# Transformer block with four gated mixers and a gated feed-forward

A Trainium2 kernel in Tile, and a series of changes to it. Each change is traced through the code, then its result is given.

The kernel pushes 256 tokens of width 2048 through a normalisation modulated by `ada`, four mixers with gates and branch projections, an output projection with residual, and a gated feed-forward. Each `ada_tile` loads a weight tile and reduces it on the vector engine into one column of `ada`; the 48 columns for v = 2, 3, 4 wait in `todo` and are taken between other units. In the large projections, weights and activations are split into a float32r high and low part, and each product is three matmuls accumulating in a PSUM bank. The mixers are Python generators whose steps are issued between gate units and in the `until` calls, so their place in the code is set largely by the pacing constants. Tile tracks the reads and writes of every tile and derives all waits from the order of the code; slots of one tag are passed on in that order.

## The inputs

The reference program's inputs, by name, type and shape:

~~~text
x: float32 [1, 256, 2048]
c: float32 [1, 2048]
ada_w: float32 [1, 2048, 12288]
ada_b: float32 [1, 12288]
norm_g: float32 [1, 4, 2048]
w_in: float32 [1, 2048, 5656]
rel_bias: float32 [32, 4]
diff_lambda: float32 [1, 4, 64]
ml_conv: float32 [1, 4, 1024]
ml_gate_b: float32 [1, 2, 4]
gla_wa2: float32 [1, 16, 256]
gla_ba: float32 [1, 256]
s5_a_re: float32 [1, 32, 64]
s5_a_im: float32 [1, 32, 64]
s5_log_dt: float32 [1, 32]
s5_b_re: float32 [1, 32, 64, 16]
s5_b_im: float32 [1, 32, 64, 16]
s5_c_re: float32 [1, 32, 16, 64]
s5_c_im: float32 [1, 32, 16, 64]
s5_d: float32 [1, 32, 16]
s5_glu_w: float32 [1, 512, 512]
s5_glu_b: float32 [1, 512]
w_branch: float32 [1, 4, 512, 2048]
w_gate: float32 [1, 4, 2048, 2048]
b_gate: float32 [1, 4, 2048]
w_out: float32 [1, 2048, 2048]
ffn_w_in: float32 [1, 2048, 11264]
ffn_w_out: float32 [1, 5632, 2048]
~~~

## The kernel

This version passes the check below. Parts that the changes do not touch are left out, as marked.

~~~python
import math
from contextlib import ExitStack
import numpy as np
import concourse.bass as bass
import concourse.tile as tile
from concourse import mybir
from concourse._compat import with_exitstack
F32 = mybir.dt.float32
F32R = mybir.dt.float32r
I32 = mybir.dt.int32
AF = mybir.ActivationFunctionType
ALU = mybir.AluOpType
AX = mybir.AxisListType
PSUM = bass.MemoryType.PSUM
DRAM = bass.MemoryType.DRAM
P = 128
SEQ = 256
D = 2048
NK = D // P
HID = 5632
NJ = HID // P
EPS = 1e-6
LAM_INIT = 0.8 - 0.6 * math.exp(-0.3 * 0)
ROUNDS = (4, 4, 4, 4)
CH = 1024
NB = 4
NR = 3
NF4 = 15
NA = 4
NPRE = 1
AR = (0.5, 0.5, 0.5, 0.5)
AB = 1
NATIVE = ()
S5R = (0.67, 0.67, 0.67, 0.67)
NLEAD = 4
GROUPS = ("gl_r", "gl_v", "da_q", "da_k", "da_v", "s5_u", "ml_q", "ml_k", "ml_v", "ml_o", "gl_qk")
TOKEN_MAJOR = ("da_v", "ml_v", "ml_o", "gl_v", "gl_r")
NEG = -1.0e30
MAGIC = 12582912.0
TWO_PI = 2.0 * math.pi
PI_LO = 3.1415925
VP = {}
# ... lines 43 to 47 left out
VPW = _o
@with_exitstack
def trunk(ctx: ExitStack, tc: tile.TileContext, A: dict, out: bass.AP, dbg=None):
    nc = tc.nc
    ve, se, te, sy = nc.vector, nc.scalar, nc.tensor, nc.sync
    def tt(o, a, b, op):
        return ve.tensor_tensor(out=o, in0=a, in1=b, op=op)
    def ts(o, a, s1, s2, op0, op1=None):
        if op1 is None:
            return ve.tensor_scalar(out=o, in0=a, scalar1=s1, scalar2=None, op0=op0)
        return ve.tensor_scalar(out=o, in0=a, scalar1=s1, scalar2=s2, op0=op0, op1=op1)
    def stt(o, a, s, b, op0, op1, accum=None):
        return ve.scalar_tensor_tensor(out=o, in0=a, scalar=s, in1=b, op0=op0, op1=op1, accum_out=accum)
    def act(o, i, f, bias=None, scale=None, accum=None):
        kw = {}
        if bias is not None:
            kw["bias"] = bias
        if scale is not None:
            kw["scale"] = scale
        if accum is not None:
            kw["accum_out"] = accum
        return se.activation(out=o, in_=i, func=f, **kw)
    def mm(o, l, r, start, stop):
        return te.matmul(o, lhsT=l, rhs=r, start=start, stop=stop, skip_group_check=True)
    def tap(name, ap):
        if dbg is not None and name in dbg:
            sy.dma_start(dbg[name], ap)
    MUL, ADD, SUB, MAX, MIN = ALU.mult, ALU.add, ALU.subtract, ALU.max, ALU.min
    cp = ctx.enter_context(tc.tile_pool(name="cp", bufs=1))
    ring = ctx.enter_context(tc.tile_pool(name="ring", bufs=1))
    hxp = ctx.enter_context(tc.tile_pool(name="hxp", bufs=NK))
    pmm = ctx.enter_context(tc.tile_pool(name="pmm", bufs=4, space=PSUM))
    pmx = ctx.enter_context(tc.tile_pool(name="pmx", bufs=2, space=PSUM))
    ps5 = ctx.enter_context(tc.tile_pool(name="ps5", bufs=1, space=PSUM))
    def mmtile():
        return pmm.tile([P, 512], F32, name="mmt", tag="mmt")
    def mxtile():
        return pmx.tile([P, 512], F32, name="mxt", tag="mxt")
    early = [None]
    def load(src, ada=False):
        if ada and early[0] is not None:
            raw = early[0].tile([P, 2048], F32, name="raw0", tag="raw0", bufs=NA)
        else:
            raw = ring.tile([P, 2048], F32, name="raw", tag="raw", bufs=NR)
        w = src.shape[-1]
        sy.dma_start(raw[:, :w], src)
        return raw[:, :w]
    def split(raw, pool=None, nb=NB):
        pool = pool or ring
        parts = []
        for h in range(0, raw.shape[-1], CH):
            s = raw[:, h : min(h + CH, raw.shape[-1])]
            n = s.shape[-1]
            hi = pool.tile([P, CH], F32R, name="whi", tag="whi", bufs=nb)
            lo = pool.tile([P, CH], F32R, name="wlo", tag="wlo", bufs=nb)
            se.copy(hi[:, :n], s)
            tt(lo[:, :n], s, hi[:, :n].bitcast(F32), SUB)
            parts.append((hi, lo))
        def get(off, width):
            hi, lo = parts[off // CH]
            o = off % CH
            return hi[:, o : o + width], lo[:, o : o + width]
        return get
    def weights(src, pool=None, nb=NB):
        return split(load(src), pool, nb)
    cb = cp.tile([P, D], F32, name="cb")
    vp = cp.tile([P, VPW], F32, name="vp")
    ones = cp.tile([P, P], F32, name="ones")
    ve.memset(ones, 1.0)
    epst = cp.tile([P, 1], F32, name="epst")
    ve.memset(epst, EPS)
    def V(name):
        a, b = VP[name]
        return vp[:, a:b]
    mixers = ExitStack()
    f4 = mixers.enter_context(tc.tile_pool(name="f4", bufs=NF4))
    first = ExitStack()
    fp = first.enter_context(tc.tile_pool(name="fp", bufs=1))
    early[0] = fp
    def f4t(name):
        return f4.tile([P, 4, 256], F32, name=name, tag="f4")
    for q in range(2):
        t = f4t("crow").rearrange("p a b -> p (a b)")
        sy.dma_start(t[0:1, :], A["c_row"][:, q * 1024 : q * 1024 + 1024])
        for b in range(2):
            ps = mmtile()
# ... lines 134 to 136 left out
    ada = cp.tile([P, 96], F32, name="ada")
    def ada_tile(v, j):
        raw = load(A["ada"][v, j], ada=True)
        col = ada[:, v * 16 + j : v * 16 + j + 1]
        stt(raw, raw, 1.0, cb, MUL, MUL, accum=col)
        if v > 1 and j == 15:
            tt(ada[:, v * 16 : v * 16 + 16], ada[:, v * 16 : v * 16 + 16], vp[:, v * 16 : v * 16 + 16], ADD)
    for j in range(NPRE):
        ada_tile(0, j)
        ada_tile(1, j)
    sy.dma_start(vp, A["vp"])
    xq = []
    for q in range(4):
        t = f4t(f"xT{q}")
        sy.dma_start(t, A["xT"][:, 4 * q : 4 * q + 4, :])
        xq.append(t)
    pss = mxtile()
    for q in range(4):
        sq = f4t("sq")
        act(sq, xq[q], AF.Square)
        for k in range(4):
            mm(pss[:, :256], ones, sq[:, k, :], q == 0 and k == 0, q == 3 and k == 3)
    rb = fp.tile([P, 256], F32, name="rb")
    act(rb, pss[:, :256], AF.Sqrt, bias=epst, scale=1.0 / D)
    ve.reciprocal(out=rb, in_=rb)
    amul = cp.tile([P, 32], F32, name="amul")
    hx = []
    def chunks():
        for j in range(NK):
            for v in range(2):
                if j >= NPRE:
                    ada_tile(v, j)
                    yield
            x = xq[j // 4][:, j % 4, :]
            tt(ada[:, j : 32 : 16], ada[:, j : 32 : 16], vp[:, j : 32 : 16], ADD)
            t = hxp.tile([P, 512], F32R, name="hx", tag="hx")
            a = amul[:, j : j + 1]
            stt(a, ada[:, 16 + j : 17 + j], 1.0, vp[:, 96 + j : 97 + j], ADD, MUL)
            stt(x, x, a, rb, MUL, MUL)
            act(x, x, AF.Identity, bias=ada[:, j : j + 1])
            se.copy(t[:, 0:256], x)
            tt(t[:, 256:512], x, t[:, 0:256].bitcast(F32), SUB)
            hx.append(t)
            yield
    chunk_steps = chunks()
    def mm3(o, whl, xhl, start, stop):
        wh, wl = whl
        mm(o, wh, xhl[:, 0:256], start, False)
        mm(o, wh, xhl[:, 256:512], False, False)
        mm(o, wl, xhl[:, 0:256], False, stop)
    def mm3t(o, whl, xhl, tok, start, stop):
        wh, wl = whl
        xh = xhl[:, tok * P : tok * P + P]
        xl = xhl[:, 256 + tok * P : 256 + tok * P + P]
        mm(o, xh, wh, start, False)
        mm(o, xh, wl, False, False)
        mm(o, xl, wh, False, stop)
    proj = {}
    held = {"gl_r": [mxtile(), mxtile()],
            "gl_v": [ps5.tile([P, 512], F32, name="hs0", tag="ys"), ps5.tile([P, 512], F32, name="hs1", tag="bu")]}
    small = cp.tile([P, 256], F32, name="small")
    def group_mm(gname, banks, get, ks, f, l):
        for b in range(2):
            if gname in TOKEN_MAJOR:
                for i, (o, k) in enumerate(ks):
                    mm3t(banks[b], get(o * 512, 512), hx[k], b, f and i == 0, l and i == len(ks) - 1)
            else:
                for n in range(2):
                    for i, (o, k) in enumerate(ks):
                        mm3(banks[b][:, n * 256 : n * 256 + 256], get(o * 512 + (2 * b + n) * P, P),
                            hx[k], f and n == 0 and i == 0, l and i == len(ks) - 1)
    def group_out(gname, banks, first):
        if first:
            proj[gname] = f4t(gname)
        flat = proj[gname].rearrange("p a b -> p (a b)")
        for b in range(2):
            dst = flat[:, b * 512 : b * 512 + 512]
            if first:
                se.copy(dst, banks[b])
            else:
                tt(dst, banks[b], dst, ADD)
    def need(j):
        while len(hx) <= j:
            next(chunk_steps)
    k0 = 0
    for r, kr in enumerate(ROUNDS):
        last = r == len(ROUNDS) - 1
        ahead = 0 if last else 3 * ROUNDS[r + 1]
        rest = GROUPS
        if r == 0:
            lead, rest = GROUPS[:NLEAD], GROUPS[NLEAD:]
            lb = {g: held[g] if g in held else [mmtile(), mmtile()] for g in lead}
            for ka in range(0, kr, 2):
                kb = min(ka + 2, kr)
                need(kb - 1)
                for g, gname in enumerate(lead):
                    get = weights(A["w_in0"][g][:, ka * 512 : kb * 512])
                    group_mm(gname, lb[gname], get, [(k - ka, k) for k in range(ka, kb)], ka == 0, kb == kr)
            for gname in lead:
                if gname not in held:
                    group_out(gname, lb[gname], True)
        need(k0 + kr - 1)
        for i, gname in enumerate(rest):
            g = GROUPS.index(gname)
            gets = [weights(A[f"w_in{r}"][g][:, c : min(c + 2048, kr * 512)]) for c in range(0, kr * 512, 2048)]
            def get(off, width):
                return gets[off // 2048](off % 2048, width)
            keep = gname in held
            banks = held[gname] if keep else [mmtile(), mmtile()]
            group_mm(gname, banks, get, [(k, k0 + k) for k in range(kr)], r == 0 or not keep, True)
            if not keep or last:
                group_out(gname, banks, r == 0 or keep)
            for _ in range(ahead * (i + 1) // len(rest) - ahead * i // len(rest)):
                next(chunk_steps)
        get = weights(A[f"w_sm{r}"])
        bank = mmtile()
        for k in range(kr):
            mm3(bank[:, :256], get(k * P, P), hx[k0 + k], k == 0, k == kr - 1)
        if r == 0:
            se.copy(small, bank[:, :256])
        else:
            tt(small, bank[:, :256], small, ADD)
        k0 += kr
    for n in GROUPS:
        tap(n, proj[n])
    tap("small", small)
    tap("ada", ada)
    first.close()
    early[0] = None
    mt = mixers.enter_context(tc.tile_pool(name="mt", bufs=2, reuse_waits="tile"))
    def A1(shape, name):
        return mt.tile(shape, F32, name=name, tag="A1", bufs=6)
    def A2(shape, name):
        return mt.tile(shape, F32, name=name, tag="A2", bufs=5)
    ident = cp.tile([P, P], F32, name="ident")
    sy.dma_start(ident, A["ident"])
    tri = mt.tile([P, P], F32, name="tri", tag="tri", bufs=1)
    sy.dma_start(tri, A["tri"])
    biasT = f4t("biasT")
    nlam = mt.tile([P, 1], F32, name="nlam", tag="nlam", bufs=1)
    dpool = mixers.enter_context(tc.tile_pool(name="dpool", bufs=1, space=DRAM))
    otag = {}
    def otile(i, h):
        t = mt.tile([P, 256], F32, name=f"o{i}{h}", tag="o", bufs=8)
        otag[i, h] = t
        return t
    def put_o(i, src):
        for h in range(4):
            ps = mxtile()
            for tb in range(2):
                te.transpose(ps[:, tb * P : tb * P + P], src[:, tb, h * P : h * P + P], ident)
            se.copy(otile(i, h), ps[:, 0:256])
            yield
    def rms_scale(ss, n, c):
        act(ss, ss, AF.Sqrt, bias=epst[: ss.shape[0]], scale=1.0 / n)
        ve.reciprocal(out=ss, in_=ss)
        if c != 1.0:
            ts(ss, ss, c, None, MUL)
    def mixer_da():
        oh = A2([33, 384], "oh")
        sy.dma_start(oh, A["onehot"])
        rl = mt.tile([33, 4], F32, name="rl", tag="rl", bufs=1)
        sy.dma_start(rl, A["relb"])
        flip = A1([P, P], "flip")
        sy.dma_start(flip, A["flip"])
        dl = A1([P, 256], "dl")
        sy.dma_start(dl, A["dlam"].broadcast_to([P, 256]))
        ps = mxtile()
        mm(ps[:4, :384], rl, oh, True, True)
        srow = A2([4, 384], "srow")
        se.copy(srow, ps[:4, :384])
        sd = dpool.tile([4, 384], F32, name="sd")
        sy.dma_start(sd, srow)
        hank = f4t("hank")
        src = bass.AP(tensor=sd.tensor, offset=sd.offset, ap=[[1, P], [384, 4], [1, 256]])
        sy.dma_start(hank, src)
        yield
        for hp in range(2):
            ps = mxtile()
            for n in range(2):
                mm(ps[:, n * 256 : n * 256 + 256], flip, hank[:, 2 * hp + n, :], n == 0, True)
            se.copy(biasT[:, 2 * hp : 2 * hp + 2, :].rearrange("p a b -> p (a b)"), ps)
        dv = dl.rearrange("p (a b d) -> p a b d", a=2, b=2)
        pr = A1([P, 2, 64], "pr")
        tt(pr, dv[:, :, 0, :], dv[:, :, 1, :], MUL)
        d2 = mt.tile([P, 2], F32, name="d2", tag="d2", bufs=1)
# ... lines 323 to 331 left out
        ss = mt.tile([P, 8], F32, name="ssa", tag="ssa", bufs=1)
        for h in range(4):
            L = [A2([P, 384], "lg") for _ in range(2)]
            st = mt.tile([P, 12], F32, name="st", tag="st")
# ... lines 336 to 351 left out
            for tb in range(2):
                J = P * (tb + 1)
# ... lines 354 to 377 left out
    def log_sigmoid(z, e):
        act(e, z, AF.Abs)
        act(e, e, AF.Exp, scale=-1.0)
        act(e, e, AF.Ln, bias=1.0)
        stt(z, z, 0.0, e, MIN, SUB)
    def mixer_ml():
# ... lines 384 to 422 left out
        col = mt.tile([P, 16], F32, name="mcol", tag="mcol", bufs=1)
# ... lines 424 to 429 left out
        for hp in range(2):
# ... lines 431 to 433 left out
            M = A2([P, 4, P], "mM")
            tt(M, pb.rearrange("p (a b) -> p a b", b=P), trib, ADD)
            E = []
# ... lines 437 to 444 left out
            for n in range(2):
# ... lines 446 to 460 left out
                dn = mt.tile([P, 2], F32, name="mdn", tag="mdn")
# ... lines 462 to 469 left out
    def mixer_gl():
# ... lines 471 to 514 left out
        for li, L in enumerate((128, 64, 32, 16, 8, 4, 2, 1)):
            nb = 512 // (2 * L)
            E = A2([P, 512], "gE")
# ... lines 518 to 531 left out
        for tb in range(2):
# ... lines 533 to 538 left out
            ss = mt.tile([P, 4], F32, name="gss", tag="gss")
# ... lines 540 to 549 left out
    def mixer_s5():
        sp = mt.tile([P, 20, 16], F32, name="sp", tag="sp", bufs=1)
# ... lines 552 to 557 left out
        ts(k_, th, 1.0 / TWO_PI, MAGIC, MUL, ADD)
        ts(k_, k_, MAGIC, None, SUB)
        c1 = 6.28125
        c2 = float(np.array(int(np.float32(TWO_PI - c1).view(np.int32)) & ~0xFFF, np.int32).view(np.float32))
        c3 = TWO_PI - c1 - c2
        stt(r_, k_, -c1, th, MUL, ADD)
        stt(r_, k_, -c2, r_, MUL, ADD)
        stt(r_, k_, -c3, r_, MUL, ADD)
        ts(r_, r_, PI_LO, -PI_LO, MIN, MAX)
        act(si, r_, AF.Sin)
        act(t0, r_, AF.Abs)
        hp = mt.tile([P, 1], F32, name="hp", tag="hp", bufs=1)
# ... lines 570 to 572 left out
        ts(ph, r_, 1.0 / TWO_PI, 192.0, MUL, ADD)
        ts(ph, ph, 192.0, None, SUB)
        stt(pl, ph, -c1, r_, MUL, ADD)
        stt(pl, ph, -c2, pl, MUL, ADD)
        stt(pl, ph, -c3, pl, MUL, ADD)
        ts(pl, pl, 1.0 / TWO_PI, None, MUL)
        stt(nr, co, 1.0, mag, MUL, MUL)
        ts(nr, nr, -1.0, None, ADD)
        tt(ni, si, mag, MUL)
        tt(den, are, are, MUL)
# ... lines 583 to 590 left out
        tt(t0, nr, aim, MUL)
        tt(fi, fi, t0, SUB)
        tt(fi, fi, den, MUL)
        yield
        iota = mt.tile([P, 256], F32, name="iota", tag="iota", bufs=1)
        sy.dma_start(iota, A["iota"])
        u = proj["s5_u"]
        z = u
        def sbt(shape, name):
            return mt.tile(shape, F32, name=name, tag="sb", bufs=5)
        for n in range(4):
            bd = sbt([P, 2, 4, 32], "bd")
            sy.dma_start(bd, A["s5_b"][:, :, 4 * n : 4 * n + 4, :])
            cd = sbt([P, 2, 4, 32], "cd")
            sy.dma_start(cd, A["s5_c"][:, :, 4 * n : 4 * n + 4, :])
            ts(cd[:, 1], cd[:, 1], -1.0, None, MUL)
            frb = fr[:, 4 * n : 4 * n + 4].unsqueeze(2).broadcast_to([P, 4, 32])
            fib = fi[:, 4 * n : 4 * n + 4].unsqueeze(2).broadcast_to([P, 4, 32])
            ba = sbt([P, 2, 4, 32], "ba")
            bb = sbt([P, 2, 4, 32], "bb")
            for c in range(2):
                tt(ba[:, c], bd[:, c], frb, MUL)
                tt(bb[:, c], bd[:, 1 - c], fib, MUL)
            tt(ba[:, 0], ba[:, 0], bb[:, 0], SUB)
            tt(ba[:, 1], ba[:, 1], bb[:, 1], ADD)
            bbT = sbt([P, 2, P], "bbT")
            pb = ps5.tile([P, 2, 256], F32, name="bu", tag="bu")
            for c in range(2):
                te.transpose(pb[:, c, 0:P], ba[:, c].rearrange("p t f -> p (t f)"), ident)
            se.copy(bbT, pb[:, :, 0:P])
            yield
            ys = ps5.tile([P, 256], F32, name="ys", tag="ys")
            for ii in range(4):
                i = 4 * n + ii
                rows = slice(ii * 32, ii * 32 + 32)
                cs = mt.tile([P, 2, 256], F32, name="cs", tag="cs")
                fx = mt.tile([P, 256], F32, name="fx", tag="fx", bufs=1)
                ts(fx, iota, ph[:, i : i + 1], MAGIC, MUL, ADD)
                ts(fx, fx, MAGIC, None, SUB)
                stt(fx, iota, ph[:, i : i + 1], fx, MUL, SUB)
                stt(fx, iota, pl[:, i : i + 1], fx, MUL, ADD)
                ts(fx, fx, 0.5, -0.5, MIN, MAX)
                act(cs[:, 1], fx, AF.Sin, scale=2 * PI_LO)
                act(fx, fx, AF.Abs)
                act(cs[:, 0], fx, AF.Sin, bias=hp, scale=-2 * PI_LO)
                if i == 0:
                    tap("cs0", cs)
                bu = ps5.tile([P, 2, 256], F32, name="bu", tag="bu")
                for c in range(2):
                    mm(bu[:, c, :], bbT[rows, c, :], u[rows, n, :], c == 0, True)
                Cb = cs[:, 0:1, :].broadcast_to([P, 2, 256])
                Sb = cs[:, 1:2, :].broadcast_to([P, 2, 256])
                pc = mt.tile([P, 2, 256], F32, name="pc", tag="s5w", bufs=4)
                pq = mt.tile([P, 2, 256], F32, name="pq", tag="s5w", bufs=4)
                tt(pc, bu, Cb, MUL)
                tt(pq, bu, Sb, MUL)
                tt(pc[:, 0], pc[:, 0], pq[:, 1], ADD)
                tt(pc[:, 1], pc[:, 1], pq[:, 0], SUB)
                zz = mt.tile([P, 2, 256], F32, name="zz", tag="s5w", bufs=4)
                mg = mag[:, i : i + 1].broadcast_to([P, 256])
# ... lines 651 to 654 left out
                xc = mt.tile([P, 2, 256], F32, name="xc", tag="s5w", bufs=4)
                xs = mt.tile([P, 2, 256], F32, name="xs", tag="s5w", bufs=4)
                tt(xc, zz, Cb, MUL)
                tt(xs, zz, Sb, MUL)
                tt(xc[:, 0], xc[:, 0], xs[:, 1], SUB)
                tt(xc[:, 1], xc[:, 1], xs[:, 0], ADD)
                for c in range(2):
                    mm(ys[rows, :], cd[:, c, ii, :], xc[:, c, :], c == 0, c == 1)
                yield
            stt(z[:, n, :], u[:, n, :], V("s5_d")[:, n : n + 1], ys, MUL, ADD)
            tap(f"y{n}", z[:, n, :])
            act(z[:, n, :], z[:, n, :], AF.Gelu_apprx_tanh)
            yield
        gw = load(A["glu_w"])
        for n in range(4):
# ... lines 670 to 672 left out
            sg = mt.tile([P, 256], F32, name="sg", tag="fx", bufs=1)
            act(sg, pg[:, :256], AF.Sigmoid, bias=V("glu_b")[:, n : n + 1])
            tt(otile(3, n), sg, z[:, n, :], MUL)
            yield
    done = [0]
    adacc = [0]
    todo = [(v, j) for v in (2, 3, 4) for j in range(NK)]
    def take_ada(n):
        for _ in range(n):
            if todo:
                ada_tile(*todo.pop(0))
    sig = {}
    def gate_unit(i, n):
        if n % 4 == 0:
            sig[i, n // 4] = f4t(f"sig{i}{n // 4}")
        get = weights(A["w_gate"][i, n])
        if n % 2 == 0:
            gate_unit.bank = mmtile()
        bank = gate_unit.bank[:, (n % 2) * 256 : (n % 2) * 256 + 256]
        for k in range(NK):
            mm3(bank, get(k * P, P), hx[k], k == 0 and n % 2 == 0, k == NK - 1)
        act(sig[i, n // 4][:, n % 4, :], bank, AF.Identity, bias=V("b_gate")[:, i * 16 + n : i * 16 + n + 1])
        if n == NK - 1:
            for q in range(4):
                act(sig[i, q], sig[i, q], AF.Sigmoid)
    merged = []
    osplit = {}
    def branch_unit(i, ng):
        native = i in NATIVE
        if native:
            raw = load(A["w_branch"][i, ng])
        else:
            if ng == 0:
                for k in range(4):
                    tag, n = ("s5w", 4) if i == 3 else ("A2", 5)
                    t = mt.tile([P, 512], F32R, name="os", tag=tag, bufs=n)
                    se.copy(t[:, 0:256], otag[i, k])
                    tt(t[:, 256:512], otag[i, k], t[:, 0:256].bitcast(F32), SUB)
                    osplit[i, k] = t
            get = weights(A["w_branch"][i, ng])
        take_ada(AB)
        for b in range(2):
            bank = mmtile()
            for n in range(2):
                for k in range(4):
                    c = k * 512 + (2 * b + n) * P
                    o = bank[:, n * 256 : n * 256 + 256]
                    f = n == 0 and k == 0
                    if native:
                        mm(o, raw[:, c : c + P], otag[i, k], f, k == 3)
                    else:
                        mm3(o, get(c, P), osplit[i, k], f, k == 3)
            s = sig[i, ng].rearrange("p a b -> p (a b)")[:, b * 512 : b * 512 + 512]
            tt(s, bank, s, MUL)
            if i > 0:
                m = sig[0, ng].rearrange("p a b -> p (a b)")[:, b * 512 : b * 512 + 512]
                tt(m, m, s, ADD)
            if i == 3:
                for n in range(2):
                    t = hxp.tile([P, 512], F32R, name="mx", tag="hx")
                    merged.append(t)
                    mv = m[:, n * 256 : n * 256 + 256]
                    se.copy(t[:, 0:256], mv)
                    tt(t[:, 256:512], mv, t[:, 0:256].bitcast(F32), SUB)
    def chain(*gs):
        for g in gs:
            yield from g
    serial, s5 = chain(mixer_da(), mixer_ml(), mixer_gl()), mixer_s5()
    def drive(g, steps):
        for _ in range(steps):
            if next(g, "end") == "end":
                return
    def until(g, i):
        while (i, 3) not in otag:
            next(g)
    def gates(i):
        for n in range(NK):
            gate_unit(i, n)
            drive(serial, 3)
            done[0] += S5R[i]
            while done[0] >= 1:
                done[0] -= 1
                drive(s5, 1)
            adacc[0] += AR[i]
            while adacc[0] >= 1:
                adacc[0] -= 1
                take_ada(1)
    gates(0)
    gates(1)
    until(serial, 1)
    for i in range(2):
        for ng in range(4):
            branch_unit(i, ng)
    gates(2)
    until(serial, 2)
    for ng in range(4):
        branch_unit(2, ng)
    gates(3)
    until(s5, 3)
    for ng in range(4):
        branch_unit(3, ng)
    for i in range(4):
        tap(f"mg{i}", sig[0, i])
    mixers.close()
    late = ctx.enter_context(tc.tile_pool(name="late", bufs=1, reuse_waits="tile"))
    x1 = []
    for tok in range(2):
        t = late.tile([P, D], F32, name=f"x1_{tok}")
        sy.dma_start(t, A["x_tok"][tok])
        x1.append(t)
    rowd = ctx.enter_context(tc.tile_pool(name="rowd", bufs=2, space=DRAM))
    def gate_row(v, gidx):
        g = cp.tile([P, 16], F32, name=f"gcol{v}")
        tt(g, ada[:, v * 16 : v * 16 + 16], V("norm_g")[:, gidx * 16 : gidx * 16 + 16], MUL)
        ps = mxtile()
        te.transpose(ps[:16, :P], g, ident)
        gt = cp.tile([16, P], F32, name=f"grow{v}", tag="grow")
        se.copy(gt, ps[:16, :P])
        row = rowd.tile([16, P], F32, name=f"rowd{v}", tag="rowd")
        sy.dma_start(row, gt)
        return row.rearrange("a b -> (a b)").unsqueeze(0)
    hid_stack = ExitStack()
    mid = hid_stack.enter_context(tc.tile_pool(name="mid", bufs=1, reuse_waits="tile"))
    gm = mid.tile([P, D], F32, name="gm")
    sy.dma_start(gm, gate_row(2, 1).broadcast_to([P, D]))
    mixt = [mid.tile([P, D], F32, name=f"mixt{tok}") for tok in range(2)]
    def sqsum(src, dst):
        j = mid.tile([P, 512], F32, name="sqj", tag="sqj", bufs=1)
        act(j, src, AF.Square, accum=dst)
    def token_major(src, xhl, nkq, cg, out_fn, ahead=1, pool=None, nb=NB):
        banks = [mmtile(), mmtile()]
        kq = 0
        while kq < nkq:
            n = ahead if kq == nkq - ahead else 1
            gets = [weights(src[cg, kq + i], pool, nb) for i in range(n)]
            for tok in range(2):
                for i in range(n):
                    for k in range(4):
                        mm3t(banks[tok], gets[i](k * 512, 512), xhl[4 * (kq + i) + k], tok,
                             kq + i == 0 and k == 0, kq + i == nkq - 1 and k == 3)
                if kq + n == nkq:
                    out_fn(tok, banks[tok])
            kq += n
    st1 = [mid.tile([P, 12], F32, name=f"st1_{tok}") for tok in range(2)]
    h2 = []
    def second_norm(tok):
        st = st1[tok]
        ve.tensor_reduce(out=st[:, 4:5], in_=st[:, 0:4], axis=AX.X, op=ADD)
        rms_scale(st[:, 4:5], D, 1.0)
        for q in range(4):
            cs_ = slice(q * 512, q * 512 + 512)
            stt(x1[tok][:, cs_], mixt[tok][:, cs_], st[:, 4:5], x1[tok][:, cs_], MUL, ADD)
            act(mixt[tok][:, cs_], x1[tok][:, cs_], AF.Square, accum=st[:, 5 + q : 6 + q])
        ve.tensor_reduce(out=st[:, 9:10], in_=st[:, 5:9], axis=AX.X, op=ADD)
        rms_scale(st[:, 9:10], D, 1.0)
        tap(f"x1_{tok}", x1[tok])
        for q in range(4):
            cs_ = slice(q * 512, q * 512 + 512)
            ts(mixt[tok][:, cs_], x1[tok][:, cs_], st[:, 9:10], None, MUL)
            ps = mxtile()
            for i in range(4):
                te.transpose(ps[:, i * P : i * P + P], mixt[tok][:, (4 * q + i) * P : (4 * q + i) * P + P], ident)
            for i in range(4):
                j = 4 * q + i
                if tok == 0:
                    h2.append(hxp.tile([P, 512], F32R, name=f"h2_{j}", tag="hx"))
                hf = mid.tile([P, P], F32, name="hf2", tag="hf2", bufs=2)
                ts(hf, ps[:, i * P : i * P + P], amul[:, 16 + j : 17 + j], ada[:, 48 + j : 49 + j], MUL, ADD)
                hi = h2[j][:, tok * P : tok * P + P]
                se.copy(hi, hf)
                tt(h2[j][:, 256 + tok * P : 256 + tok * P + P], hf, hi.bitcast(F32), SUB)
    def mix_out(cg):
        cs_ = slice(cg * 512, cg * 512 + 512)
        def f(tok, bank):
            sqsum(bank, st1[tok][:, cg : cg + 1])
            tt(mixt[tok][:, cs_], bank, gm[:, cs_], MUL)
            if cg == 3:
                second_norm(tok)
        return f
    for cg in range(4):
        take_ada(len(todo))
        if cg < 3:
            token_major(A["w_out"], merged, 4, cg, mix_out(cg))
        else:
            token_major(A["w_out"], merged, 4, cg, mix_out(cg), 4, mid, 8)
        if cg == 0:
            act(st1[0][:, 11:12], st1[0][:, 0:1], AF.Sqrt)
            stt(amul[:, 16:32], ada[:, 64:80], 1.0, vp[:, 96 + 32 : 96 + 48], ADD, MUL)
    hid_stack.close()
    hp_ = ctx.enter_context(tc.tile_pool(name="hp", bufs=1, reuse_waits="tile"))
    hid = []
    for j in range(NJ):
        bank = mmtile()
        gets = [weights(A["ffn_in"][j, s]) for s in range(2)]
        order = [(k, s) for s in range(2) for k in range(NK)] if j else [(k, s) for k in range(NK) for s in range(2)]
        for k, s in order:
            mm3(bank[:, s * 256 : s * 256 + 256], gets[s](k * P, P), h2[k], s == 0 and k == 0, k == NK - 1)
        sa = hp_.tile([P, 256], F32, name="sa", tag="sa", bufs=2)
        act(sa, bank[:, 0:256], AF.Silu)
        tt(sa, bank[:, 256:512], sa, MUL)
        t = hp_.tile([P, 512], F32R, name=f"hid{j}")
        se.copy(t[:, 0:256], sa)
        tt(t[:, 256:512], sa, t[:, 0:256].bitcast(F32), SUB)
        hid.append(t)
        if j % 2 == 0 and j // 2 < NK:
            ada_tile(5, j // 2)
    grow = gate_row(5, 3)
    gf = []
    for q in range(4):
        t = hxp.tile([P, 512], F32, name="gf", tag="hx")
        sy.dma_start(t, grow[:, q * 512 : q * 512 + 512].broadcast_to([P, 512]))
        gf.append(t)
    st2 = [cp.tile([P, 6], F32, name=f"st2_{tok}") for tok in range(2)]
    yt = {}
    def ffn_out(cg):
        def f(tok, bank):
            jt = hxp.tile([P, 512], F32, name="jt", tag="hx")
            act(jt, bank, AF.Square, accum=st2[tok][:, cg : cg + 1])
            y = hxp.tile([P, 512], F32, name="yt", tag="hx")
            tt(y, bank, gf[cg], MUL)
            yt[tok, cg] = y
        return f
    for cg in range(4):
        token_major(A["ffn_out"], hid, NJ // 4, cg, ffn_out(cg), 2 if cg == 3 else 1)
        if cg == 0:
            act(st2[0][:, 5:6], st2[0][:, 0:1], AF.Sqrt)
    for tok in range(2):
        rs = st2[tok][:, 4:5]
        ve.tensor_reduce(out=rs, in_=st2[tok][:, 0:4], axis=AX.X, op=ADD)
        rms_scale(rs, D, 1.0)
        for cg in range(4):
            xs = x1[tok][:, cg * 512 : cg * 512 + 512]
            stt(xs, yt[tok, cg], rs, xs, MUL, ADD)
            (sy if cg % 2 == 0 else se).dma_start(out[tok, :, cg * 512 : cg * 512 + 512], xs)
def layout(i):
    f = np.float32
# ... lines 909 to 915 left out
    def fm(v, n):
        return np.asarray(v, f).reshape(n, P).T
    def st(v):
        return np.asarray(v, f).reshape(16, P).T
    vp = np.zeros((P, VPW), f)
    def put(name, arr):
        s, e = VP[name]
        vp[: arr.shape[0], s:e] = arr
# ... lines 924 to 964 left out
    def bd(v, chan_first):
        v = np.asarray(v, f)[0]
        v = v.transpose(0, 2, 1) if chan_first else v
        o = np.zeros((P, 16, 32), f)
        for t in range(16):
            for g in range(2):
                o[g * 64 : g * 64 + 64, t, g * 16 : g * 16 + 16] = v[2 * t + g]
        return o
# ... lines 973 to 997 left out
def kernel(**inputs):
# ... lines 999 to 1003 left out
    for name, arr in host.items():
        arrays[f"in_{name}"] = arr
        aps[name] = nc.dram_tensor(f"in_{name}", arr.shape, F32, kind="ExternalInput").ap()
    out = nc.dram_tensor("out_x", (2, P, D), F32, kind="ExternalOutput").ap()
# ... lines 1008 to 1012 left out
~~~

## The check

Each version is built for the chip and then run in the instruction-level simulator with its race detector on. The run must end, and the outputs must be finite and agree with the reference within bounds. A version can fail by a data race (a PSUM bank conflict among them), a semaphore race, a deadlock, NaN or inf, wrong values, a read of memory that it has not written, or a refusal by the build. The simulator fills memory that was never written with NaN and refuses most reads of bytes that still belong to an earlier tile. Tile gives a tile its slot at its first write; tiles of one tag take their slots in the order in which the code first writes them, while other ready work may be reordered; a deadlock over slots is found when the kernel is built.

## Change 1, to the kernel above

~~~diff
--- before.py
+++ after.py
@@ -27,6 +27,8 @@
 NR = 3
 NF4 = 15
 NA = 4
+HP = 300
+SER = 3
 NPRE = 1
 AR = (0.5, 0.5, 0.5, 0.5)
 AB = 1
@@ -748,7 +750,7 @@
     def gates(i):
         for n in range(NK):
             gate_unit(i, n)
-            drive(serial, 3)
+            drive(serial, SER)
             done[0] += S5R[i]
             while done[0] >= 1:
                 done[0] -= 1
@@ -804,6 +806,7 @@
         kq = 0
         while kq < nkq:
             n = ahead if kq == nkq - ahead else 1
+            take_ada(1)
             gets = [weights(src[cg, kq + i], pool, nb) for i in range(n)]
             for tok in range(2):
                 for i in range(n):
@@ -815,7 +818,7 @@
             kq += n
     st1 = [mid.tile([P, 12], F32, name=f"st1_{tok}") for tok in range(2)]
     h2 = []
-    def second_norm(tok):
+    def residual(tok):
         st = st1[tok]
         ve.tensor_reduce(out=st[:, 4:5], in_=st[:, 0:4], axis=AX.X, op=ADD)
         rms_scale(st[:, 4:5], D, 1.0)
@@ -826,6 +829,8 @@
         ve.tensor_reduce(out=st[:, 9:10], in_=st[:, 5:9], axis=AX.X, op=ADD)
         rms_scale(st[:, 9:10], D, 1.0)
         tap(f"x1_{tok}", x1[tok])
+    def second_norm(tok):
+        st = st1[tok]
         for q in range(4):
             cs_ = slice(q * 512, q * 512 + 512)
             ts(mixt[tok][:, cs_], x1[tok][:, cs_], st[:, 9:10], None, MUL)
@@ -844,13 +849,18 @@
     def mix_out(cg):
         cs_ = slice(cg * 512, cg * 512 + 512)
         def f(tok, bank):
-            sqsum(bank, st1[tok][:, cg : cg + 1])
-            tt(mixt[tok][:, cs_], bank, gm[:, cs_], MUL)
-            if cg == 3:
-                second_norm(tok)
+            if cg < 3:
+                sqsum(bank, st1[tok][:, cg : cg + 1])
+                tt(mixt[tok][:, cs_], bank, gm[:, cs_], MUL)
+                return
+            with tc.high_priority(offset=HP * tok):
+                sqsum(bank, st1[tok][:, cg : cg + 1])
+                tt(mixt[tok][:, cs_], bank, gm[:, cs_], MUL)
+                residual(tok)
+            second_norm(tok)
         return f
     for cg in range(4):
-        take_ada(len(todo))
+        take_ada(len(todo) - (12, 8, 4, 0)[cg])
         if cg < 3:
             token_major(A["w_out"], merged, 4, cg, mix_out(cg))
         else:
~~~

The change splits second_norm into residual and second_norm, wraps the last column group's residual work in tc.high_priority, and spreads leftover take_ada calls through token_major. Two things are to be checked: whether every column of `ada[:, 64:80]` is final before the stt into amul reads it, and whether the prioritised sqsum and residual keep the order of sqj, st1, mixt and x1 accesses.

`todo` starts with 3 × 16 = 48 entries. The four `gates` calls make 64 gate units at `AR` 0.5, which take 32, and the 16 `branch_unit` calls take `AB` = 1 each, so 32 + 16 = 48 and the list is empty before the loop over `cg`. `take_ada(len(todo) - (12, 8, 4, 0)[cg])` then runs over a negative or zero range, and `take_ada(1)` finds nothing. Columns 64 to 79 and the `tt` that adds `vp` at j = 15 all precede the `stt` into `amul`, which waits on them as reader of the same tile.

For `cg` 3, `f` issues `sqsum`, the `tt` into `mixt`, `residual(tok)` and then `second_norm(tok)`, the former order. The priority offset, 0 for half 0 and 300 for half 1, chooses only among ready instructions; the accesses to one tile keep their dependencies. Half 1 may pass `second_norm(0)`, but it uses `st1[1]`, `mixt[1]`, `x1[1]` and `banks[1]`, and shares only read operands and the `sqj` slot. The single `sqj` slot goes to half 0 first and is freed by its one `act`.

Verdict: it passes the check.

Result: the version passed the check.

## Change 2, on top of change 1

~~~diff
--- before.py
+++ after.py
@@ -30,10 +30,10 @@
 HP = 300
 SER = 3
 NPRE = 1
-AR = (0.5, 0.5, 0.5, 0.5)
+AR = (.25,.25,.5,.5)
 AB = 1
 NATIVE = ()
-S5R = (0.67, 0.67, 0.67, 0.67)
+S5R = (.75,.75,.6,.6)
 NLEAD = 4
 GROUPS = ("gl_r", "gl_v", "da_q", "da_k", "da_v", "s5_u", "ml_q", "ml_k", "ml_v", "ml_o", "gl_qk")
 TOKEN_MAJOR = ("da_v", "ml_v", "ml_o", "gl_v", "gl_r")
~~~

The change alters the pacing constants in gates: AR falls to .25 for the first two branches, and S5R becomes .75 for the first two and .6 for the last two. Two things are to be checked: whether each `otile(3, n)` is first written after the reads that free its "o" slot, and whether all of `ada[:, 64:80]` is written before the stt into amul reads it.

The "o" tag has 8 slots, filled by the tiles of mixers 0 and 1. `branch_unit(0, 0)` and `branch_unit(1, 0)` make the last reads of those, when they build `osplit`. Before them `gates(0)` and `gates(1)` drive `s5` for 32 × .75 = 24 steps. The printed yields of `mixer_s5` alone put 1 + 4 × 6 = 25 steps ahead of the one that writes `otile(3, 0)`. Its first write thus follows both branch units in the code, and this place holds.

`todo` has 48 entries, with v = 4 last. `gates` now takes 4 + 4 + 8 + 8 = 24 and the 16 branch units take 16, so 40 are issued and j = 8 to 15 of v = 4 remain. At `cg` 0 the call is `take_ada(8 - 12)`, an empty range. `token_major` runs four trips with one `take_ada(1)` each, which adds j = 8 to 11.

Directly afterwards, still at `cg` 0, the `stt` reads `ada[:, 64:80]`. Columns 76 to 79 have no earlier writer, and the `tt` adding `vp` at j = 15 has not been issued either. The read covers memory never written.

Verdict: it reads memory that it has not written, or goes out of bounds.

Result: the version read memory that it had not written, or went out of bounds.

~~~text
RuntimeError: Attempt to read data for sbuf tensor ada_101 (id: 12) accessed memory that's partially uninitialized
~~~

## Change 3, on top of change 1

~~~diff
--- before.py
+++ after.py
@@ -29,6 +29,7 @@
 NA = 4
 HP = 300
 SER = 3
+AW = (0,1)*6
 NPRE = 1
 AR = (0.5, 0.5, 0.5, 0.5)
 AB = 1
@@ -143,6 +144,11 @@
         stt(raw, raw, 1.0, cb, MUL, MUL, accum=col)
         if v > 1 and j == 15:
             tt(ada[:, v * 16 : v * 16 + 16], ada[:, v * 16 : v * 16 + 16], vp[:, v * 16 : v * 16 + 16], ADD)
+    todo = [(v, j) for v in (2, 3, 4) for j in range(NK)]
+    def take_ada(n):
+        for _ in range(n):
+            if todo:
+                ada_tile(*todo.pop(0))
     for j in range(NPRE):
         ada_tile(0, j)
         ada_tile(1, j)
@@ -678,11 +684,6 @@
             yield
     done = [0]
     adacc = [0]
-    todo = [(v, j) for v in (2, 3, 4) for j in range(NK)]
-    def take_ada(n):
-        for _ in range(n):
-            if todo:
-                ada_tile(*todo.pop(0))
     sig = {}
     def gate_unit(i, n):
         if n % 4 == 0:
@@ -779,9 +780,7 @@
     late = ctx.enter_context(tc.tile_pool(name="late", bufs=1, reuse_waits="tile"))
     x1 = []
     for tok in range(2):
-        t = late.tile([P, D], F32, name=f"x1_{tok}")
-        sy.dma_start(t, A["x_tok"][tok])
-        x1.append(t)
+        x1.append(late.tile([P, D], F32, name=f"x1_{tok}"))
     rowd = ctx.enter_context(tc.tile_pool(name="rowd", bufs=2, space=DRAM))
     def gate_row(v, gidx):
         g = cp.tile([P, 16], F32, name=f"gcol{v}")
@@ -860,14 +859,16 @@
             second_norm(tok)
         return f
     for cg in range(4):
-        take_ada(len(todo) - (12, 8, 4, 0)[cg])
+        if cg in (1, 2):
+            sy.dma_start(x1[cg - 1], A["x_tok"][cg - 1])
         if cg < 3:
             token_major(A["w_out"], merged, 4, cg, mix_out(cg))
         else:
+            take_ada(len(todo))
+            stt(amul[:, 16:32], ada[:, 64:80], 1.0, vp[:, 96 + 32 : 96 + 48], ADD, MUL)
             token_major(A["w_out"], merged, 4, cg, mix_out(cg), 4, mid, 8)
         if cg == 0:
             act(st1[0][:, 11:12], st1[0][:, 0:1], AF.Sqrt)
-            stt(amul[:, 16:32], ada[:, 64:80], 1.0, vp[:, 96 + 32 : 96 + 48], ADD, MUL)
     hid_stack.close()
     hp_ = ctx.enter_context(tc.tile_pool(name="hp", bufs=1, reuse_waits="tile"))
     hid = []
~~~

The change defines todo and take_ada earlier, moves the x1 loads into column groups 1 and 2, and moves the final take_ada and the stt into amul to group 3. Two things are to be checked: whether each x1[tok] is loaded before residual(tok) reads it, and whether the ada columns read by gate_row, the amul stt and second_norm are all final by then.

`x1` is now a list of two tiles with no write; each has its own name, hence, like the two `mixt` tiles that live together in a pool of `bufs=1`, its own slot in `late`, taken at its first write. At `cg` 1 the new line loads `x1[0]`, and at `cg` 2 it loads `x1[1]`. `residual(tok)` is called only inside `f` for `cg` 3, and `second_norm` and the output loop come later still. Both loads therefore precede every read in the code, and the `stt` in `residual` waits for the load as a reader of that tile.

`todo` and `take_ada` are only defined earlier; the first call is still in `gates`. The counts are 64 × 0.5 = 32 from the gate units and 16 from the branch units, all 48 entries. `gate_row(2, 1)`, which reads columns 32 to 47, comes after the last branch unit. At `cg` 3 `take_ada(len(todo))` has nothing left, and the `stt` finds columns 64 to 79 complete. It stands before the `token_major` call whose `second_norm` reads `amul[:, 16 + j : 17 + j]` and `ada` columns 48 to 63. Columns 80 to 95 are filled in the loop over `NJ`, before `gate_row(5, 3)`.

Verdict: it passes the check.

Result: the version passed the check.
